# Multi-block network mixing differential attention, pooling, gated attention and MLPs

A Trainium2 kernel in Tile, and a series of changes to it. Each change is traced through the code, then its result is given.

The kernel handles 256 tokens of width 1024 as two halves `t` of 128 rows, through attention, feed-forward, pooling, gated linear attention and MLP blocks. Weights arrive through `Stream`: a fixed plan of blocks is emitted in order, `get` and `get32` emit until a wanted block exists, and `done` releases blocks and lets `pump` prefetch up to `R - SLACK` undone ones. Most weight products are sums of three matmuls on high and low parts; TensorE writes the PSUM tags "big", "mm" and "tr", and ScalarE and VectorE evacuate them. The attention loop is a software pipeline over (t, h) items, with its stages spread over several rounds. Data dependencies are tracked from code order, and each tag's slots pass from tile to tile in the order of first writes.

## The inputs

The reference program's inputs, by name, type and shape:

~~~text
x: float32 [1, 256, 1024]
c: float32 [1, 1024]
ctx: float32 [1, 256, 1024]
c_ctx: float32 [1024]
w_mod: float32 [2, 1024, 6144]
b_mod: float32 [2, 6144]
ln_g: float32 [2, 2, 1024]
ln_b: float32 [2, 2, 1024]
attn_w_qkv: float32 [1, 1024, 3072]
attn_lambda: float32 [1, 4, 64]
attn_subln_g: float32 [1, 128]
attn_w_o: float32 [1, 1024, 1024]
pool_w: float32 [1, 4, 256, 256]
pool_scale: float32 [1, 1024]
ffn_w_in: float32 [2, 1024, 5632]
ffn_w_out: float32 [2, 2816, 1024]
p_2: float32 [1, 1, 256, 256]
norm_mix_2: float32 [1, 1024]
w_in_2: float32 [1, 1024, 8208]
gla_gate_w2_2: float32 [1, 16, 512]
gla_gate_b_2: float32 [1, 512]
gla_out_norm_2: float32 [1, 4, 256]
moba_q_norm_2: float32 [1, 128]
moba_k_norm_2: float32 [1, 128]
w_branch_a_2: float32 [1, 1024, 1024]
w_branch_b_2: float32 [1, 1024, 1024]
w_out_2: float32 [1, 1024, 1024]
norm_mlp_2: float32 [1, 1024]
w_up_2: float32 [1, 1024, 4096]
w_down_2: float32 [1, 4096, 1024]
norm_ple_2: float32 [1, 1024]
w_ple_gate_2: float32 [1, 1024, 1024]
w_ple_2: float32 [1, 256, 1024]
~~~

## The kernel

This version passes the check below. Parts that the changes do not touch are left out, as marked.

~~~python
import math
from contextlib import ExitStack
import numpy as np
import concourse.bass as bass
import concourse.tile as tile
from concourse import mybir
from concourse._compat import with_exitstack
F32 = mybir.dt.float32
F32R = mybir.dt.float32r
BF16 = mybir.dt.bfloat16
U32 = mybir.dt.uint32
AF = mybir.ActivationFunctionType
OP = mybir.AluOpType
AX = mybir.AxisListType
PSUM = bass.MemoryType.PSUM
P = 128
D = 1024
T = 256
KD = D // P
DFF = 2816
DMLP = 4096
BW = 1024
ALPHA = 4.0 ** 0.25
LN_EPS = 1e-5
RMS_EPS = 1e-6
LAM_INIT = 0.8 - 0.6 * math.exp(-0.3 * 0)
HEADS = 8
GH = 4
POOL_WINDOWS = (2, 4, 8, 16)
NEG = -1e30
R = 8
RAW = 11
SLACK = 1
ACT_T = (0, 1, 2, 3)
NAT = 0
NQ = 1
NV = 10
NB = 12
XL = 9
W0 = 7
W1 = 67
W2 = 16
W3 = 40
TK8 = dict(WO=7, W2=5)
XM = 1
HN = (0, 1)
PS = (2, 2, 3, 3)
WOK = {0: (0, 1), 1: (2, 3), 3: (4, 5, 6, 7)}
ATS = {0: 3, 2: 4, 6: 4, 10: 4, 16: 2, 17: 7, 18: 1}
VAT = (0, 2, 6, 10)
TK = (2, 2, 2, 1)
GT = 4
GF = ()
WOF = (1,)
F32B = ("PT", "PLE", "PW")
KW = dict(a=5, b=0, c=0)
XR = (6, 6)
MQ = 6
BA = 6
UPM = 8
F32K = (0, 1, 2, 3, 4)
VM = (1, 1, 1, 6, 0, 0, 0, 0)
EN = (0, 2, 0)
FFN_CHUNKS = [(0, 512), (512, 512), (1024, 512), (1536, 256), (1792, 512), (2304, 512)]
U_COLS = dict(gq=(0, 512), gk=(512, 512), gv0=(1024, 512), gv1=(1536, 512), gr0=(2064, 512), gr1=(2576, 512),
              mq0=(3088, 512), mq1=(3600, 512), mk0=(4112, 512), mk1=(4624, 512), mv0=(5136, 512), mv1=(5648, 512),
              ga0=(6160, 512), ga1=(6672, 512), gb0=(7184, 512), gb1=(7696, 512))
U_ORDER = ["mq0", "mq1", "mk0", "mk1", "mv0", "mv1", "gq", "gk", "gv0", "gv1", "gb0", "gb1"]
U_ORDER2 = ["ga0", "ga1", "gr0", "gr1"]
def nblocks(key, src, row0, rows, col0, width):
    per = BW // width
    return [("w", key + (i,), src, row0 + i * per * P, per, col0, width) for i in range(rows // (per * P))]
def make_plan():
# ... lines 74 to 76 left out
    def weave(ws, ms):
        out, n = [], 0
        for i, w in enumerate(ws):
            out.append(w)
            while n < len(ms) and (n + 1) * len(ws) <= (i + 1) * len(ms):
                out.append(ms[n])
                n += 1
        return out + ms[n:]
# ... lines 85 to 133 left out
PRM = {}
# ... lines 135 to 139 left out
PRM_W = _o
CST = {}
# ... lines 142 to 145 left out
CST_W = _o
# ... lines 147 to 153 left out
def body(ctx: ExitStack, tc: tile.TileContext, wst, prm, cst, cst2, poolp, xT_d, cT_d, x_d, head, lam_d,
# ... lines 155 to 157 left out
    V, A, G, TE = nc.vector, nc.scalar, nc.gpsimd, nc.tensor
    uid = [0]
    def nm(s):
        uid[0] += 1
        return f"{s}_{uid[0]}"
    class Pool:
        def __init__(self, name, bufs=1, space=None):
            kw = {} if space is None else dict(space=space)
            self.cm = tc.tile_pool(name=name, bufs=bufs, **kw)
            self.p = self.cm.__enter__()
        def t(self, shape, tag, dt=F32, bufs=None):
            kw = {} if bufs is None else dict(bufs=bufs)
            return self.p.tile(shape, dt, tag=tag, name=nm(tag), **kw)
        def close(self):
            self.cm.__exit__(None, None, None)
# ... lines 173 to 178 left out
    def big():
        return pp.t([P, 1024], "big")
    def mmt():
        return pp.t([P, 512], "mm")
    def trt():
        return pp.t([P, 512], "tr")
    def keep(n):
        if n:
            ps = trt()
            for _ in range(n):
                TE.matmul(ps, crow[:, 0:P], crow[:, 0:512], start=True, stop=True)
    def small(w=4):
        return cp.t([P, w], f"st{w}", bufs=8)
# ... lines 192 to 200 left out
    def prmc(n):
        return prm_s[:, PRM[n][0]:PRM[n][1]]
    ident = cst_s[:, 0:128]
    plan = make_plan()
    def is32(key):
        return key[0] in F32B or (key[0] == "WO" and key[1] // 4 in WOF) or (
            key[0] == "G" and key[2] == 0 and key[1] in GF)
    class Stream:
# ... lines 209 to 266 left out
        def pump(self, mods=1):
            if self.hold:
                return
            while self.ne < len(plan):
                if plan[self.ne][0] == "m":
                    if mods == 0:
                        break
                    mods -= 1
                elif self.nw >= self.ndone + R - SLACK:
                    break
                self.emit()
        def step(self, n):
            while n and self.ne < len(plan):
                if plan[self.ne][0] != "m" and self.nw >= self.ndone + R - SLACK:
                    break
                self.emit()
                n -= 1
        def get32(self, key):
            while key not in self.raw32:
                self.emit()
            return self.raw32[key]
        def get(self, key):
            while key not in self.tiles:
                self.emit()
            return self.tiles[key]
        def done(self, *keys):
            for key in keys:
                if key in self.raw32:
                    del self.raw32[key]
                    continue
                del self.tiles[key]
                self.ndone += 1
                self.pump()
# ... lines 300 to 303 left out
        def mods(self, l, nbs):
            while not all((l, nb) in self.mods_done for nb in nbs):
                self.emit()
    st = Stream()
    cur = {}
    def mmN(ps, lh, keys, width=512, off=0, cols=None, mid={}):
        per = BW // width
        cols = cols or width
        n = len(keys)
        for i, key in enumerate(keys):
            w32 = st.get32(key) if is32(key) else None
            hi, lo = st.get(key) if w32 is None else (None, None)
            for j in range(per):
                k = i * per + j
                if k in mid:
                    mid[k]()
                if w32 is not None:
                    TE.matmul(ps, lh(k), w32[:, j * width + off:j * width + off + cols], start=k == 0,
                              stop=i == n - 1 and j == per - 1)
                    continue
                sl = slice(j * width + off, j * width + off + cols)
                h, l = lh(k)
                s = k == 0
                e = i == n - 1 and j == per - 1
                TE.matmul(ps, h, hi[:, sl], start=s, stop=False)
                TE.matmul(ps, h, lo[:, sl], start=False, stop=False)
                TE.matmul(ps, l, hi[:, sl], start=False, stop=e)
    def mmK(halves, lh, key, first, last):
        if is32(key):
            w = st.get32(key)
            for f in range(2):
                TE.matmul(halves[f], lh, w[:, f * 512:(f + 1) * 512], start=first, stop=last)
            return
        h, l = lh
        hi, lo = st.get(key)
        for w, b in ((hi, 0), (lo, 1)):
            for f in range(2):
                TE.matmul(halves[f], h, w[:, f * 512:(f + 1) * 512], start=first and b == 0, stop=False)
        for f in range(2):
            TE.matmul(halves[f], l, hi[:, f * 512:(f + 1) * 512], start=False, stop=last)
# ... lines 344 to 355 left out
    def halves(ps):
        return [ps[:, 0:512], ps[:, 512:1024]]
    def xlh(t):
        return lambda k: (xTh[:, k, t * P:(t + 1) * P], xTl[:, k, t * P:(t + 1) * P])
    def mkey(k, n):
        return [k + (i,) for i in range(n)]
    def rstd(ss, n, eps, w):
        v = small(w)
        V.tensor_scalar(v, ss, 1.0 / n, eps, op0=OP.mult, op1=OP.add)
# ... lines 365 to 384 left out
    def tok():
        return a1.t([P, D], "tok", bufs=3)
# ... lines 387 to 422 left out
    def k_lo(k, xi):
        for s_, (dh, dl) in enumerate(((hch, hcl), (xTh, xTl))):
            V.tensor_tensor(dl[:, k], xi[:, s_], dh[:, k].bitcast(F32), op=OP.subtract)
# ... lines 426 to 522 left out
    def two(ps):
        return [(ps[0], 0, 512), (ps[1], 512, 512)]
# ... lines 525 to 587 left out
    def at_exp(i):
        t, h = items[i]
        ps, sm, o_ = state.pop(i), pairs[i // 2], i % 2
        pr = [a2.t([P, 512], "p0", bufs=4), a2.t([P, 512], "p1", bufs=3)]
        A.activation(pr[0], ps[:, 0], AF.Exp, bias=sm[:, 2 * o_:2 * o_ + 1],
                     accum_out=ssum[t, h // 4][:, h % 4:h % 4 + 1])
        A.activation(pr[1], ps[:, 1], AF.Exp, bias=sm[:, 2 * o_ + 1:2 * o_ + 2], accum_out=sm[:, 4 + o_:5 + o_])
        state[i] = pr
    def at_small(i):
        t, h = items[i]
        sm = pairs[i // 2]
        V.reciprocal(sm[:, 6:8], sm[:, 4:6])
        V.scalar_tensor_tensor(sm[:, 6:8], sm[:, 6:8], nlam, ssum[t, h // 4][:, h % 4:h % 4 + 2],
                               op0=OP.mult, op1=OP.mult)
    def at_mix(i):
        pr = state[i]
        V.scalar_tensor_tensor(pr[0], pr[1], pairs[i // 2][:, 6 + i % 2:7 + i % 2], pr[0], op0=OP.mult, op1=OP.add)
        state[i] = pr[0]
    def at_tr(i):
        p0 = state.pop(i)
        ps = trt()
        for j in range(4):
            TE.transpose(ps[:, j * P:(j + 1) * P], p0[:, j * P:(j + 1) * P], ident)
        aT = a2.t([P, 512], "aT", bufs=2)
        A.activation(aT, ps, AF.Copy)
        state[i] = aT
    def at_av(i):
        t, h = items[i]
        aT = state.pop(i)
        g = (t, h // 4)
        if h % 4 == 0:
            ops[g] = mmt()
            ss[g] = small(4)
        ps = ops[g][:, (h % 4) * P:(h % 4 + 1) * P]
        for j in range(4):
            TE.matmul(ps, aT[:, j * P:(j + 1) * P], vv[:, j, h * P:(h + 1) * P], start=j == 0, stop=j == 3)
        if g == (1, 1):
            A.activation(a2.t([P, P], "jk1"), ps, AF.Square, accum_out=ss[g][:, h % 4:h % 4 + 1])
        elif h % 4 == 3:
            sq[g] = a2.t([P, 512], "jk")
            A.activation(sq[g], ops[g], AF.Square)
    def at_norm(g):
        v, r = small(4), small(4)
        if g in sq:
            V.tensor_reduce(ss[g], sq.pop(g).rearrange("p (h d) -> p h d", d=P), AX.X, OP.add)
        V.scalar_tensor_tensor(v, ssum[g], LN_EPS, ssum[g], op0=OP.mult, op1=OP.mult)
        V.scalar_tensor_tensor(v, ss[g], 1.0 / 128, v, op0=OP.mult, op1=OP.add)
        G.tensor_tensor(r, v, half_e[:, :4], op=OP.pow)
        rr[g] = r
    def at_norm2(g):
        o = a2.t([P, 512], "osb", bufs=2)
        V.tensor_tensor(o.rearrange("p (h d) -> p h d", d=P), ops[g].rearrange("p (h d) -> p h d", d=P),
                        rr[g].unsqueeze(2).to_broadcast([P, 4, P]), op=OP.mult)
        osb[g] = o
# ... lines 642 to 645 left out
    def tr_half(src, f, t, dh, dl, cols=None, pool=None, scalars=None, f32=False):
        ps = trt()
        for j in range(4):
            TE.transpose(ps[:, j * P:(j + 1) * P], src[:, j * P:(j + 1) * P], ident)
        oh = dh[:, 4 * f:4 * f + 4, t * P:(t + 1) * P]
        ol = dl[:, 4 * f:4 * f + 4, t * P:(t + 1) * P]
        pv = ps.rearrange("p (k t) -> p k t", t=P)
        if cols is None:
            if f32:
                A.activation(o32[:, :, t * P:(t + 1) * P], pv, AF.Copy, scale=scalars)
            else:
                split_evac(pv, oh, ol, scalars)
            return
        gc, bc = cols
        if bc is None:
            gj = [gc[:, 4 * f + j:4 * f + j + 1] for j in range(4)]
            for j in range(4):
                A.activation(oh[:, j], pv[:, j], AF.Copy, scale=gj[j])
            for j in range(4):
                V.scalar_tensor_tensor(ol[:, j], pv[:, j], gj[j], oh[:, j].bitcast(F32), op0=OP.mult, op1=OP.subtract)
            return
        tmp = pool.t([P, 4, P], "tev", bufs=2)
        xf[t, f] = tmp
        for j in range(4):
            k = 4 * f + j
            if j in ACT_T:
                A.activation(tmp[:, j], pv[:, j], AF.Identity, scale=gc[:, k:k + 1], bias=bc[:, k:k + 1])
            else:
                V.tensor_scalar(tmp[:, j], pv[:, j], gc[:, k:k + 1], bc[:, k:k + 1], op0=OP.mult, op1=OP.add)
        split_evac(tmp, oh, ol)
    def tr_evac(src, t, *a, **kw):
        for f in range(2):
            tr_half(src[:, 512 * f:512 * f + 512], f, t, *a, **kw)
# ... lines 679 to 681 left out
    def olh(t):
        return lambda k: o32[:, k % 4, t * P:(t + 1) * P] if k // 4 in WOF else xlh(t)(k)
    def wo0(ks):
        if not wps:
            wps.append(big())
        for k in ks:
            mmK(halves(wps[0]), olh(0)(k), ("WO", k), k == 0, k == KD - 1)
    def col_row(col, r=None):
        if r is None:
            r = row()
        for f in range(2):
            ps = trt()
            for j in range(4):
                k = 4 * f + j
                TE.transpose(ps[:, j * P:(j + 1) * P], col[:, k:k + 1].to_broadcast([P, P]), ident)
            A.activation(r[:, f * 512:(f + 1) * 512], ps, AF.Copy)
        return r
    def mcol(l, i, one=False):
# ... lines 700 to 709 left out
    def load_x():
        xa_, s_ = b1.t([P, 2, D], "xa"), b1.t([P, 2, D], "s")
        xa.extend([xa_[:, 0], xa_[:, 1]])
        s.extend([s_[:, 0], s_[:, 1]])
        for t in range(2):
            nc.sync.dma_start(xa[t], x_d[t * P:(t + 1) * P])
    def scale_x(t):
        A.activation(xa[t], xa[t], AF.Copy, scale=ALPHA)
    def at_half(n):
        t, f = items[n][0], items[n][1] // 4
        tr_half(osb[t, f], f, t, xTh, xTl, scalars=sub, f32=f in WOF)
    for i in range(n_it + 4):
        g5, g6, g7 = [items[i - n] if n <= i < n_it + n and (i - n) % 4 == 3 else None for n in (5, 6, 7)]
        last = i == n_it + 3
        if i == XL:
            load_x()
        if i == XL + 5 or i == XL + 6:
            scale_x(i - XL - 5)
        if i == n_it:
            g1c = mcol(0, 2)
        if i < n_it:
            at_scores(i)
        if 3 <= i < n_it + 3:
            at_tr(i - 3)
        if i < n_it:
            at_exp(i)
        if g7:
            at_half(i - 7)
        if i >= 4:
            at_av(i - 4)
        if i % 2 == 0 and 2 <= i < n_it + 2:
            at_small(i - 2)
        if 2 <= i < n_it + 2:
            at_mix(i - 2)
        if g6:
            at_norm2((g6[0], g6[1] // 4))
        if g5:
            at_norm((g5[0], g5[1] // 4))
        if last:
            at_norm((1, 1))
        st.step(ATS.get(i, 0))
        for tt in range(4):
            if VAT[tt] == i:
                v_proj(1, tt)
        if i - n_it in WOK:
            wo0(WOK[i - n_it])
        if i == n_it + 2:
            col_row(g1c, s[1])
        if last:
            at_norm2((1, 1))
            at_half(n_it - 1)
    st.hold = False
    st.pump()
    a2.close()
    at.close()
    pw = []
    br = Pool("br")
    pmat = br.t([P, 2, 4, 136], "pmat")
    hx = [bp.t([P, D], f"pw{t}") for t in range(2)]
    def row():
        return br.t([P, D], "row", bufs=6)
    def ln_rows(i, mul):
        out_ = []
        for src in (ln_g, ln_b):
            r = row()
            A.dma_start(r, src[i:i + 1].to_broadcast([P, D]))
            out_.append(r)
        return out_ + [mul]
    def mod_cols(l, which, ln):
        sh, sc = mcol(l, 0 + 3 * which), mcol(l, 1 + 3 * which, True)
        g = cp.t([P, 8], "Gc", bufs=3)
        b = cp.t([P, 8], "Bc", bufs=3)
        V.tensor_tensor(g, sc, prmc("lng")[:, 8 * ln:8 * ln + 8], op=OP.mult)
        V.tensor_tensor(b, sc, prmc("lnb")[:, 8 * ln:8 * ln + 8], op=OP.mult)
        V.tensor_tensor(b, b, sh, op=OP.add)
        return g, b
    def ln_a(t, ps, grow):
        sm = small(4)
        for f in range(2):
            fs = slice(f * 512, f * 512 + 512)
            V.tensor_tensor(s[t][:, fs], ps[:, fs], grow[:, fs], op=OP.mult)
            V.scalar_tensor_tensor(s[t][:, fs], s[t][:, fs], 1.0, xa[t][:, fs], op0=OP.mult, op1=OP.add,
                                   accum_out=sm[:, f:f + 1])
        V.tensor_scalar(sm[:, 1:2], sm[:, 0:1], sm[:, 1:2], -1.0 / D, op0=OP.add, op1=OP.mult)
        A.activation(ps, s[t], AF.Square, bias=sm[:, 1:2], accum_out=sm[:, 2:3])
        return sm
    def ln_p(t, ps):
# ... lines 797 to 800 left out
        return sm
    def ln_core(t, ps, grow, fill=None):
        sm = ln_p(t, ps) if grow is None else ln_a(t, ps, grow)
        if fill is not None:
            fill()
        r = rstd(sm[:, 2:3], D, LN_EPS, 1)
        V.tensor_scalar(s[t], s[t], sm[:, 1:2], r, op0=OP.add, op1=OP.mult)
    def ln_out(t, ps, grow, dst, g, b, mid=lambda f: None):
        sm = ln_a(t, ps, grow)
        V.scalar_tensor_tensor(dst, s[t], sm[:, 1:2], g, op0=OP.add, op1=OP.mult)
        r = rstd(sm[:, 2:3], D, LN_EPS, 1)
        for f in range(2):
            fs = slice(f * 512, f * 512 + 512)
            V.scalar_tensor_tensor(dst[:, fs], dst[:, fs], r, b[:, fs], op0=OP.mult, op1=OP.add)
            mid(f)
        return sm[:, 1:2], r
    def ln_norm(t, mr):
        nmr = small(1)
        V.tensor_tensor(nmr, mr[0], mr[1], op=OP.mult)
        A.activation(s[t], s[t], AF.Identity, scale=mr[1], bias=nmr)
    def next_xa(t, rows, parts=(0, 1)):
        d = xa[t]
        if 0 in parts:
            V.scalar_tensor_tensor(d, s[t], rows[2], rows[0], op0=OP.mult, op1=OP.mult)
        if 1 in parts:
            V.scalar_tensor_tensor(d, rows[1], rows[2], d, op0=OP.mult, op1=OP.add)
    def linK8(name, lh_of, mid0, after0, mid1, after1, ps0=None):
        if ps0 is not None:
            mid0()
        else:
            ps0 = big()
            for k in range(KD):
                mmK(halves(ps0), lh_of(0)(k), (name, k), k == 0, k == KD - 1)
                if k == 4:
                    mid0()
        after0(ps0)
        ps1 = big()
        for k in range(KD):
            if k == TK8[name]:
                mid1()
                keys = [(name, q) for q in range(k, KD)]
                mmK_tail(halves(ps1), [lh_of(1)(q) for q in range(k, KD)], keys)
                st.done(*keys[:2])
                st.hold = True
                st.done(*keys[2:])
                break
            mmK(halves(ps1), lh_of(1)(k), (name, k), k == 0, False)
            st.done((name, k))
            if name == "WO" and k == 3:
                st.hold = True
        after1(ps1)
        st.hold = False
        st.pump()
    def ffn(l, fp, x1_ready, after0, mid1, after1, mid):
        J = len(FFN_CHUNKS)
        ops_ = None
        hT = {}
        hs = {}
        def gu(j, t, which, ps, mid={}):
            c0, w = FFN_CHUNKS[j]
            n = D * w // (P * BW)
            lh = xlh(t)
            if is32((which, l, j)):
                lh = lambda k: xf[t, k // 4][:, k % 4]
            mmN(ps[:, :w], lh, mkey((which, l, j), n), width=w, mid=mid)
        def do_g(j, t):
            ps = mmt()
            gu(j, t, "G", ps)
            w = FFN_CHUNKS[j][1]
            h = fp.t([P, 512], f"h{t}", bufs=2)
            A.activation(h[:, :w], ps[:, :w], AF.Silu)
            hs[j, t] = h
        def do_u(j, t, mid={}):
            ps = mmt()
            gu(j, t, "U", ps, mid)
            w = FFN_CHUNKS[j][1]
            h = hs[j, t]
            V.tensor_tensor(h[:, :w], h[:, :w], ps[:, :w], op=OP.mult)
        def fin(j, which):
            c0, w = FFN_CHUNKS[j]
            st.done(*mkey((which, l, j), D * w // (P * BW)))
        def tr(j, t):
            w = FFN_CHUNKS[j][1]
            n = w // P
            h = hs.pop((j, t))
            ps = trt()
            for i in range(n):
                TE.transpose(ps[:, i * P:(i + 1) * P], h[:, i * P:(i + 1) * P], ident)
            hh = fp.t([P, 4, P], f"hh{t}", F32R, bufs=2)
            hl = fp.t([P, 4, P], f"hl{t}", F32R, bufs=2)
            pv = ps.rearrange("p (k t) -> p k t", t=P)[:, :n]
            split_evac(pv, hh[:, :n], hl[:, :n])
            hT[j, t] = (hh, hl)
        def o(j, t, done):
            n = FFN_CHUNKS[j][1] // P
            hh, hl = hT.pop((j, t))
            if j == J - 1:
                keys = [("O", l, j, i) for i in range(n)]
                mmK_tail(halves(ops_[t]), [(hh[:, i], hl[:, i]) for i in range(n)], keys)
                if done:
                    st.done(*keys[:HN[l]])
                    st.hold = True
                    st.done(*keys[HN[l]:])
                return
            for i in range(n):
                mmK(halves(ops_[t]), (hh[:, i], hl[:, i]), ("O", l, j, i), j == 0 and i == 0, False)
                if done:
                    st.done(("O", l, j, i))
        for j in range(J):
            if j == 0:
# ... lines 911 to 927 left out
                fin(j, "U")
            if j in mid:
                mid[j]()
            if j < J - 1:
                if j > 0:
                    o(j - 1, 0, False)
                tr(j, 0)
                if j > 0:
                    o(j - 1, 1, True)
                    tr(j, 1)
            else:
                tr(j, 0)
                if l == 1:
                    st.get(("O", l, j, FFN_CHUNKS[j][1] // P - 1))
                o(j - 1, 0, False)
                tr(j, 1)
                o(j, 0, False)
                if l == 0:
                    for b in range(2):
                        st.prescale(("PW", b))
                after0(ops_[0])
                if l == 0:
                    st.hold = True
                o(j - 1, 1, True)
                mid1()
                o(j, 1, True)
                after1(ops_[1])
                if l == 1:
                    st.hold = False
                    st.pump()
    fp = Pool("fp")
    def core(t):
        def f(ps):
            ln_core(t, ps, cur["grow"], lambda: st.step(2 * t))
        return f
    def x_t(t):
        def f():
            tr_evac(s[t], t, xTh, xTl, cur["cols"], fp)
        return f
    def mid_xa():
        for t in range(2):
            next_xa(t, cur["rows"])
    def wo_mid():
        cur["cols"] = mod_cols(0, 1, 0)
        cur["rows"] = ln_rows(0, ALPHA)
    wo_t0 = x_t(0)
    cur["grow"] = s[1]
    linK8("WO", olh, wo_mid, core(0), wo_t0, core(1), wps[0])
    nx = {}
    def mid_g2c():
        nx["g2c"] = mcol(0, 5)
        nx["rows"] = ln_rows(1, ALPHA)
        A.dma_start(pmat, poolp)
    def mid_g2r():
        nx["g2"] = col_row(nx["g2c"])
    def mid_gb():
        nx["gb"] = mod_cols(1, 0, 1)
        g1p = cp.t([P, 8], "g1p")
        V.tensor_tensor(g1p, mcol(1, 2), prmc("psc"), op=OP.mult)
        nx["g1p"] = g1p
    def mid_gbr():
        nx["G"], nx["B"] = col_row(nx["gb"][0]), col_row(nx["gb"][1])
        cur["grow"] = col_row(nx["g1p"])
        nx["cols"] = mod_cols(1, 1, 2)
    mrs = {}
    pb = []
    def pooled(t, ibs):
        if not pb:
            pb.extend([mmt(), mmt()] + halves(big()))
        for ib in ibs:
            o_ = (ib % 2) * T + (0 if t == 0 else 120)
            TE.matmul(pb[ib // 2][:, o_:o_ + 136], hx[t][:, ib * P:(ib + 1) * P], pmat[:, t, ib // 2, :],
                      start=t == 0 and ib % 2 == 0, stop=t == 1, skip_group_check=True)
    def ac0(t):
        def f(ps):
            if t == 1:
                pooled(0, range(8))
                keep(KW["a"])
            mrs[t] = ln_out(t, ps, nx["g2"], hx[t], nx["G"], nx["B"],
                            lambda f: pooled(1, range(4 * f, 4 * f + 4)) if t == 1 else None)
        return f
    def mid_pool():
        ln_norm(0, mrs[0])
        next_xa(0, nx["rows"])
        st.step(PS[0])
# ... lines 1013 to 1079 left out
    def mid1_c():
        nx["g2c"] = mcol(1, 5)
        nx["rows"] = ln_rows(3, 1.0)
# ... lines 1083 to 1098 left out
        def f(ps):
            st.step(fill[0])
            ln_out(t, ps, nx["g2"], xa[t], nx["rows"][0], nx["rows"][1])
            st.step(fill[1])
            rms_core(t, fill=fill[2])
        return f
    def rx_t(t, gcols):
        tr_evac(s[t], t, xTh, xTl, (gcols, None))
# ... lines 1107 to 1134 left out
    def c2c(n):
        o_ = CST2["tri"][0]
        a, b = CST2[n]
        return c2d[:, a:b] if b <= o_ else c2[:, a - o_:b - o_]
    def proj(c, t, fin, mid={}):
        ps = mmt()
        mmN(ps, xlh(t), mkey((c,), 4), mid=mid)
        if fin:
            st.done(*mkey((c,), 4))
        return ps
    qk_wait = []
    def qk_evac(c, t, ps):
        m = mo.t([P, 512], "mt", bufs=3)
        A.activation(m, ps, AF.Copy)
        sm = small(4)
        for j in range(4):
            jk = mo.t([P, P], "jk", bufs=2)
            A.activation(jk, ps[:, j * P:(j + 1) * P], AF.Square, accum_out=sm[:, j:j + 1])
        r = rstd(sm, 128, RMS_EPS, 4)
        mvw = m.rearrange("p (h d) -> p h d", d=P)
        V.tensor_tensor(mvw, mvw, r.unsqueeze(2).to_broadcast([P, 4, P]), op=OP.mult)
        qk_wait.append((c, t, m))
    def qk_tr():
        c, t, m = qk_wait.pop(0)
        ps = trt()
        for j in range(4):
            TE.transpose(ps[:, j * P:(j + 1) * P], m[:, j * P:(j + 1) * P], ident)
        dst, g = (qT, mqs) if c[1] == "q" else (kT2, prmc("mkg"))
        h0 = 4 * int(c[2])
        V.tensor_scalar(dst[:, h0:h0 + 4, t * P:(t + 1) * P], ps.rearrange("p (h t) -> p h t", t=P), g, None,
                        op0=OP.mult)
    seq = [("mq0", 0), ("mq1", 0), ("mq0", 1), ("mq1", 1), ("mk0", 0), ("mk0", 1), ("mk1", 0), ("mk1", 1)]
    for i, (c, t) in enumerate(seq):
        if i == 2 and MQ == 8:
            rx_t(1, prmc("nmix"))
        ps = proj(c, t, t == 1, {MQ: lambda: rx_t(1, prmc("nmix"))} if i == 1 else {})
        qk_evac(c, t, ps)
        if i >= 2:
            qk_tr()
    mo_o = {}
    mo_sum = {}
    mo_st = {}
    groups = [(0, g) for g in range(2)] + [(1, g) for g in range(4)]
    def mo_s(t, g):
        nh, nk = (4, 128) if t == 0 else (2, 256)
        if g == 0:
            mo_sum[t] = small(8)
        ps = trt()
        sc = mo.t([P, 512], "sc", bufs=2)
        mx = small(4)
        dd = c2c("d0") if t == 0 else c2c("d1")
        for j in range(nh):
            h = nh * g + j
            TE.matmul(ps[:, j * nk:(j + 1) * nk], qT[:, h, t * P:(t + 1) * P], kT2[:, h, 0:nk], start=True, stop=True)
        for j in range(nh):
            h = nh * g + j
            sl = slice(j * nk, (j + 1) * nk)
            V.scalar_tensor_tensor(sc[:, sl], dd, 2.0 ** -(h + 1), ps[:, sl], op0=OP.mult, op1=OP.add)
        V.tensor_reduce(mx[:, :nh], sc.rearrange("p (h k) -> p h k", k=nk), AX.X, OP.max, negate=True)
        for j in range(nh):
            h = nh * g + j
            sl = slice(j * nk, (j + 1) * nk)
            A.activation(sc[:, sl], sc[:, sl], AF.Exp, bias=mx[:, j:j + 1], accum_out=mo_sum[t][:, h:h + 1])
        mo_st[t, g] = sc
    def mo_t(t, g):
        sc = mo_st.pop((t, g))
        ps = trt()
        for j in range(4):
            TE.transpose(ps[:, j * P:(j + 1) * P], sc[:, j * P:(j + 1) * P], ident)
        pT = mo.t([P, 512], "pT", bufs=2)
        A.activation(pT, ps, AF.Copy)
        mo_st[t, g] = pT
    def mo_av(t, g):
        pT = mo_st.pop((t, g))
        nh, nk = (4, 1) if t == 0 else (2, 2)
        if g == 0:
            mo_o[t] = big()
        for j in range(nh):
            h = nh * g + j
            for i in range(nk):
                o_ = (j * nk + i) * P
                TE.matmul(mo_o[t][:, h * P:(h + 1) * P], pT[:, o_:o_ + P], mv[:, i, h * P:(h + 1) * P],
                          start=i == 0, stop=i == nk - 1)
        if h == HEADS - 1:
# ... lines 1219 to 1222 left out
    side = []
    steps = []
    for i in range(len(groups) + 2):
        if i < len(groups):
            steps.append(lambda i=i: mo_s(*groups[i]))
        if 1 <= i <= len(groups):
            steps.append(lambda i=i: mo_t(*groups[i - 1]))
        if i >= 2:
            steps.append(lambda i=i: mo_av(*groups[i - 2]))
    seq = [(c, t) for c in ("mv0", "mv1", "gq", "gk", "gv0", "gv1") for t in range(2)]
    per = -(-len(steps) // 9)
    for i, (c, t) in enumerate(seq):
        ps = proj(c, t, t == 1 and c[:2] != "mv")
        dst = dict(mv=mv, gv=gv, gq=gq, gk=gk)[c[:2]][:, t]
        if c[2:]:
            dst = dst[:, 512 * int(c[2]):512 * int(c[2]) + 512]
        A.activation(dst, ps, AF.Copy)
        if t == 1 and c[:2] == "mv":
            st.done(*mkey((c,), 4))
        while qk_wait:
            qk_tr()
        if i >= 2:
            for _ in range(per):
                if steps:
                    steps.pop(0)()
    while steps:
        steps.pop(0)()
    mo.close()
    g2 = Pool("g2")
    obT = [g2.t([P, KD, T], f"obT{i}", F32R) for i in range(2)]
    tr_evac(s[0], 0, *obT)
# ... lines 1254 to 1259 left out
    G.memset(glT[32:33], 1.0)
    qkd = g2.t([P, 2, GH, T], "qkd")
    qd, kd = qkd[:, 0], qkd[:, 1]
    AT = [gq[:, t].rearrange("p (h t) -> p h t", t=P) for t in range(2)]
    la = [g2.t([P, 512], f"la{t}") for t in range(2)]
    dec = [g2.t([P, GH, 2], f"dec{t}") for t in range(2)]
    eb = {}
    go = {}
    def tmp():
        return g2.t([P, 512], "gtmp", bufs=GT)
    def g_lr():
        ps = mmt()
        wlh, wll = st.get(("LR",))
        for k in range(KD):
            for n, (a, b) in enumerate(((wlh, xTh), (wll, xTh), (wlh, xTl))):
# ... lines 1275 to 1277 left out
        A.activation(glT[:16], ps[:16, :T], AF.Copy)
    def g_z(t):
        ps = trt()
        TE.matmul(ps, glT[:, t * P:(t + 1) * P], w2b, start=True, stop=True)
        e = tmp()
        A.activation(e, ps, AF.Abs)
        A.activation(e, e, AF.Exp, scale=-1.0)
        A.activation(e, e, AF.Ln, bias=1.0)
        V.scalar_tensor_tensor(la[t], ps, 0.0, e, op0=OP.min, op1=OP.subtract)
    def g_b(t):
        ps = trt()
        for h in range(GH):
            TE.matmul(ps[:, h * P:(h + 1) * P], la[t][:, h * P:(h + 1) * P], c2c("tri"), start=True, stop=True)
        e1, e2 = tmp(), tmp()
        A.activation(e1, ps, AF.Exp)
        A.activation(e2, ps, AF.Exp, scale=-1.0)
        V.tensor_copy(dec[t], e1.rearrange("p (h t) -> p h t", t=P)[:, :, 63::64])
        eb[t] = (e1, e2)
    def g_kl(t):
        ps = trt()
        TE.matmul(ps, c2c("stri"), la[t], start=True, stop=True)
        A.activation(la[t], ps, AF.Exp)
    def g_qk(t):
        e1, e2 = eb[t]
        for src, e, dst in ((gq, e1, qd), (gk, e2, kd)):
            ps = trt()
            for h in range(GH):
                TE.transpose(ps[:, h * P:(h + 1) * P], src[:, t, h * P:(h + 1) * P], ident)
            pv, ev = ps.rearrange("p (h t) -> p h t", t=P), e.rearrange("p (h t) -> p h t", t=P)
            d = dst[:, :, t * P:(t + 1) * P]
            if src is gq:
                V.scalar_tensor_tensor(d, pv, 128.0 ** -0.5, ev, op0=OP.mult, op1=OP.mult)
            else:
                V.tensor_tensor(d, pv, ev, op=OP.mult)
        V.tensor_tensor(gk[:, t], gk[:, t], la[t], op=OP.mult)
        V.memset(gq[:, t], 0.0)
    def g_a(t):
        ps = trt()
        for h in range(GH):
            TE.matmul(ps[:, h * P:(h + 1) * P], kd[:, h, t * P:(t + 1) * P], qd[:, h, t * P:(t + 1) * P],
                      start=True, stop=True)
        for h in range(GH):
            V.copy_predicated(AT[t][:, h], c2c("msk").bitcast(U32), ps[:, h * P:(h + 1) * P])
    gst = {}
    def g_kv(h):
        S = g2.t([P, 3, T], "gst", bufs=2)
        gst[h] = S
        dsts, pk = [], [trt(), trt()]
        for c in range(3):
            t, o_ = c // 2, (c % 2) * 64
            dsts.append(pk[c % 2][:, t * T:t * T + T])
            TE.matmul(dsts[c], gk[o_:o_ + 64, t, h * P:(h + 1) * P], gv[o_:o_ + 64, t, h * T:(h + 1) * T],
                      start=True, stop=True)
        for c, dst in enumerate(dsts):
            t = c // 2
            if c == 0:
                V.tensor_copy(S[:, 0], dst)
            else:
                V.scalar_tensor_tensor(S[:, c], S[:, c - 1], dec[t][:, h, c % 2:c % 2 + 1], dst, op0=OP.mult, op1=OP.add)
    def g_o(t, h):
        if h == 0:
            go[t] = big()
        ps = go[t][:, h * T:(h + 1) * T]
        TE.matmul(ps, AT[t][:, h], gv[:, t, h * T:(h + 1) * T], start=True, stop=False, skip_group_check=True)
        for c in range(2):
            n = 2 * t + c
            if n == 0:
                continue
            TE.matmul(ps[64 * c:64 * c + 64], qd[:, h, t * P + 64 * c:t * P + 64 * c + 64], gst[h][:, n - 1],
                      start=False, stop=c == 1, skip_group_check=True)
    def g_fin(t):
        sm = small(4)
        jk = tmp()
        for h in range(GH):
            A.activation(jk[:, :T], go[t][:, h * T:(h + 1) * T], AF.Square, accum_out=sm[:, h:h + 1])
        r = rstd(sm, T, RMS_EPS, 4)
        for h in range(GH):
            sl = slice(h * T, (h + 1) * T)
            V.scalar_tensor_tensor(gs[t][:, sl], go[t][:, sl], r[:, h:h + 1], gs[t][:, sl], op0=OP.mult, op1=OP.mult)
    g_lr()
    tr_evac(s[1], 1, *obT)
    seq = [("gb0", 0), ("gb0", 1), ("gb1", 0), ("gb1", 1), ("bb0", 0), ("bb0", 1), ("bb1", 0), ("bb1", 1),
           ("ga0", 0), ("ga0", 1), ("ga1", 0), ("ga1", 1), ("gr0", 0), ("gr1", 0), ("gr0", 1), ("gr1", 1)]
    steps = [lambda: (g_z(0), g_z(1)), lambda: g_b(0), lambda: (g_b(1), g_kl(0)), lambda: (g_kl(1), g_qk(0)),
             lambda: g_qk(1), lambda: (g_a(0), g_a(1)), lambda: g_kv(0)]
    for h in range(GH):
        def head(h=h):
            g_o(0, h)
            g_o(1, h)
            if h < GH - 1:
                g_kv(h + 1)
        steps.append(head)
    def oblh(t):
        return lambda k: (obT[0][:, k, t * P:(t + 1) * P], obT[1][:, k, t * P:(t + 1) * P])
    for i, (c, t) in enumerate(seq):
        f = int(c[2])
        if (c, t) == ("gr1", 1):
            tr_evac(gs[0], 0, xTh, xTl)
        sl = slice(512 * f, 512 * f + 512)
        if c == "ga0" and t == 0:
            gs_, ta_ = g2.t([P, 2, D], "obT0"), g2.t([P, 2, D], "obT1")
            gs, ta = [gs_[:, 0], gs_[:, 1]], [ta_[:, 0], ta_[:, 1]]
        if c[:2] == "bb":
            ps = mmt()
            mmN(ps, oblh(t), mkey(("bb", f), 4))
            if t == 1:
                st.done(*mkey(("bb", f), 4))
            V.scalar_tensor_tensor(tb[t][:, sl], tb[t][:, sl], 1.0, ps, op0=OP.add, op1=OP.mult)
        else:
            ps = proj(c, t, t == 1)
            if c[:2] == "gb":
                A.activation(tb[t][:, sl], ps, AF.Tanh, scale=0.5)
            elif c[:2] == "ga":
                A.activation(ta[t][:, sl], ps, AF.Tanh, scale=0.5)
            else:
                e = tmp()
                A.activation(e, ps, AF.Tanh, scale=0.5)
                V.scalar_tensor_tensor(gs[t][:, sl], e, 1.0, ps, op0=OP.add, op1=OP.mult)
                V.tensor_tensor(gs[t][:, sl], gs[t][:, sl], gon[:, sl], op=OP.mult)
        for f_ in steps[i:i + 1]:
            f_()
        if (c, t) == ("gr1", 0):
            g_fin(0)
    g_fin(1)
    yT = [g2.t([P, KD, T], "obT0", F32R), g2.t([P, KD, T], "qkd", F32R)]
    for i, (f, t) in enumerate([(0, 0), (1, 0), (0, 1), (1, 1)]):
        sl = slice(512 * f, 512 * f + 512)
        if i == 2 and BA == 8:
            tr_evac(gs[1], 1, xTh, xTl)
        ps = mmt()
        mmN(ps, xlh(t), mkey(("ba", f), 4), mid={BA: lambda: tr_evac(gs[1], 1, xTh, xTl)} if i == 1 else {})
        if t == 1:
            st.done(*mkey(("ba", f), 4))
        V.scalar_tensor_tensor(ta[t][:, sl], ta[t][:, sl], 1.0, ps, op0=OP.add, op1=OP.mult)
        V.tensor_tensor(ta[t][:, sl], ta[t][:, sl], tb[t][:, sl], op=OP.add)
        if i == 2:
            tr_evac(ta[0], 0, *yT, scalars=0.5)
    def rcore(t):
        def f(ps):
            rms_core(t, ps)
        return f
    linK8("W2", lambda t: (lambda k: (yT[0][:, k, t * P:(t + 1) * P], yT[1][:, k, t * P:(t + 1) * P])), lambda: tr_evac(ta[1], 1, *yT, scalars=0.5), rcore(0), lambda: rx_t(0, prmc("nmlp")), rcore(1))
    g2.close()
    gl.close()
    fp = Pool("fp3")
    J = DMLP // 512
    hs, hT = {}, {}
    ops_ = [big(), big()]
    def up(j, t, mid={}):
        ps = mmt()
        mmN(ps, xlh(t), mkey(("UP", j), 4), mid=mid)
        if t == 1 and j:
            st.done(*mkey(("UP", j), 4))
        h = fp.t([P, 512], f"h{t}", bufs=2)
        A.activation(h, ps, AF.Relu)
        V.tensor_tensor(h, h, h, op=OP.mult)
        if t == 1 and not j:
            st.done(*mkey(("UP", j), 4))
        hs[j, t] = h
    def trm(j, t):
        h = hs.pop((j, t))
        ps = trt()
        for i in range(4):
            TE.transpose(ps[:, i * P:(i + 1) * P], h[:, i * P:(i + 1) * P], ident)
        hh = fp.t([P, 4, P], f"hh{t}", F32R, bufs=2)
        hl = fp.t([P, 4, P], f"hl{t}", F32R, bufs=2)
        split_evac(ps.rearrange("p (k t) -> p k t", t=P), hh, hl)
        hT[j, t] = (hh, hl)
    def down(j, t, done):
        hh, hl = hT.pop((j, t))
        if j == J - 1:
            keys = [("DN", j, i) for i in range(4)]
            mmK_tail(halves(ops_[t]), [(hh[:, i], hl[:, i]) for i in range(4)], keys)
            if done:
                st.done(*keys[:2])
                st.hold = True
                st.done(*keys[2:])
            return
        for i in range(4):
            mmK(halves(ops_[t]), (hh[:, i], hl[:, i]), ("DN", j, i), j == 0 and i == 0, False)
            if done:
                st.done(("DN", j, i))
    up(0, 0, {UPM: lambda: rx_t(1, prmc("nmlp"))})
    if UPM == 8:
        rx_t(1, prmc("nmlp"))
    up(0, 1)
    trm(0, 0)
    trm(0, 1)
    for j in range(1, J):
        up(j, 0)
        up(j, 1)
        if j < J - 1:
            down(j - 1, 0, False)
            trm(j, 0)
            down(j - 1, 1, True)
            trm(j, 1)
        else:
            trm(j, 0)
            st.get(("DN", j, 3))
            down(j - 1, 0, False)
            trm(j, 1)
            down(j, 0, False)
            rcore(0)(ops_[0])
            down(j - 1, 1, True)
            rx_t(0, prmc("nple"))
            down(j, 1, True)
            rcore(1)(ops_[1])
    st.hold = False
    st.pump()
    for i, (f, t) in enumerate([(0, 0), (1, 0), (0, 1), (1, 1)]):
        sl = slice(512 * f, 512 * f + 512)
# ... lines 1489 to 1491 left out
        for q in range(n):
            w = 512 // n
            ps = mmt()[:, :w]
            mmN(ps, xlh(t), mkey(("PG", f), 4), off=q * w, cols=w)
            sl = slice(512 * f + q * w, 512 * f + q * w + w)
            e = fp.t([P, 512], "sg", bufs=2)[:, :w]
# ... lines 1498 to 1505 left out
def consts():
# ... lines 1507 to 1509 left out
    colp = np.tile(np.arange(64, dtype=f), rows)
# ... lines 1511 to 1560 left out
    def cols(a):
        return a.reshape(-1, P).T
# ... lines 1563 to 1566 left out
    def fT(a):
        return a.T.reshape(-1, P, a.shape[0]).transpose(1, 0, 2)
# ... lines 1569 to 1578 left out
def kernel(**inputs):
# ... lines 1580 to 1584 left out
    for i, a in enumerate(pack(inp)):
        a = np.ascontiguousarray(a)
        arrays[f"in_{i}_dram"] = a
        args.append(nc.dram_tensor(f"in_{i}_dram", a.shape, mybir.dt.from_np(a.dtype), kind="ExternalInput").ap())
    args.append(nc.dram_tensor("out_0_dram", (T, D), F32, kind="ExternalOutput").ap())
# ... lines 1590 to 1594 left out
~~~

## The check

Each version is built for the chip and then run in the instruction-level simulator with its race detector on. The run must end, and the outputs must be finite and agree with the reference within bounds. A version can fail by a data race (a PSUM bank conflict among them), a semaphore race, a deadlock, NaN or inf, wrong values, a read of memory that it has not written, or a refusal by the build. The simulator fills memory that was never written with NaN and refuses most reads of bytes that still belong to an earlier tile. Tile gives a tile its slot at its first write; tiles of one tag take their slots in the order in which the code first writes them, while other ready work may be reordered; a deadlock over slots is found when the kernel is built.

## Change 1, to the kernel above

~~~diff
--- before.py
+++ after.py
@@ -37,16 +37,16 @@
 NV = 10
 NB = 12
 XL = 9
-W0 = 7
-W1 = 67
+W0 = 4
+W1 = 64
 W2 = 16
 W3 = 40
 TK8 = dict(WO=7, W2=5)
 XM = 1
 HN = (0, 1)
 PS = (2, 2, 3, 3)
-WOK = {0: (0, 1), 1: (2, 3), 3: (4, 5, 6, 7)}
-ATS = {0: 3, 2: 4, 6: 4, 10: 4, 16: 2, 17: 7, 18: 1}
+WOK = {0: (0, 1), 1: (2, 3), 2: (4, 5), 3: (6, 7)}
+ATS = {0: 3, 2: 3, 6: 4, 10: 4, 12: 1, 14: 1, 16: 1, 17: 5, 18: 1, 19: 1}
 VAT = (0, 2, 6, 10)
 TK = (2, 2, 2, 1)
 GT = 4
@@ -622,7 +622,7 @@
         for j in range(4):
             TE.matmul(ps, aT[:, j * P:(j + 1) * P], vv[:, j, h * P:(h + 1) * P], start=j == 0, stop=j == 3)
         if g == (1, 1):
-            A.activation(a2.t([P, P], "jk1"), ps, AF.Square, accum_out=ss[g][:, h % 4:h % 4 + 1])
+            A.activation(a2.t([P, 512], "jk")[:, :P], ps, AF.Square, accum_out=ss[g][:, h % 4:h % 4 + 1])
         elif h % 4 == 3:
             sq[g] = a2.t([P, 512], "jk")
             A.activation(sq[g], ops[g], AF.Square)
@@ -719,7 +719,7 @@
         t, f = items[n][0], items[n][1] // 4
         tr_half(osb[t, f], f, t, xTh, xTl, scalars=sub, f32=f in WOF)
     for i in range(n_it + 4):
-        g5, g6, g7 = [items[i - n] if n <= i < n_it + n and (i - n) % 4 == 3 else None for n in (5, 6, 7)]
+        g5, g6 = [items[i - n] if n <= i < n_it + n and (i - n) % 4 == 3 else None for n in (5, 6)]
         last = i == n_it + 3
         if i == XL:
             load_x()
@@ -733,8 +733,6 @@
             at_tr(i - 3)
         if i < n_it:
             at_exp(i)
-        if g7:
-            at_half(i - 7)
         if i >= 4:
             at_av(i - 4)
         if i % 2 == 0 and 2 <= i < n_it + 2:
@@ -758,6 +756,8 @@
         if last:
             at_norm2((1, 1))
             at_half(n_it - 1)
+        if g6:
+            at_half(i - 6)
     st.hold = False
     st.pump()
     a2.close()
@@ -846,8 +846,8 @@
                 break
             mmK(halves(ps1), lh_of(1)(k), (name, k), k == 0, False)
             st.done((name, k))
-            if name == "WO" and k == 3:
-                st.hold = True
+        if name == "WO":
+            keep(KW["c"])
         after1(ps1)
         st.hold = False
         st.pump()
@@ -937,8 +937,6 @@
                     tr(j, 1)
             else:
                 tr(j, 0)
-                if l == 1:
-                    st.get(("O", l, j, FFN_CHUNKS[j][1] // P - 1))
                 o(j - 1, 0, False)
                 tr(j, 1)
                 o(j, 0, False)
@@ -958,7 +956,7 @@
     fp = Pool("fp")
     def core(t):
         def f(ps):
-            ln_core(t, ps, cur["grow"], lambda: st.step(2 * t))
+            ln_core(t, ps, cur["grow"])
         return f
     def x_t(t):
         def f():
@@ -969,8 +967,9 @@
             next_xa(t, cur["rows"])
     def wo_mid():
         cur["cols"] = mod_cols(0, 1, 0)
+    def wo_t0():
         cur["rows"] = ln_rows(0, ALPHA)
-    wo_t0 = x_t(0)
+        x_t(0)()
     cur["grow"] = s[1]
     linK8("WO", olh, wo_mid, core(0), wo_t0, core(1), wps[0])
     nx = {}
@@ -1179,7 +1178,7 @@
         nh, nk = (4, 128) if t == 0 else (2, 256)
         if g == 0:
             mo_sum[t] = small(8)
-        ps = trt()
+        ps = mmt()
         sc = mo.t([P, 512], "sc", bufs=2)
         mx = small(4)
         dd = c2c("d0") if t == 0 else c2c("d1")
@@ -1232,13 +1231,15 @@
     seq = [(c, t) for c in ("mv0", "mv1", "gq", "gk", "gv0", "gv1") for t in range(2)]
     per = -(-len(steps) // 9)
     for i, (c, t) in enumerate(seq):
-        ps = proj(c, t, t == 1 and c[:2] != "mv")
-        dst = dict(mv=mv, gv=gv, gq=gq, gk=gk)[c[:2]][:, t]
-        if c[2:]:
-            dst = dst[:, 512 * int(c[2]):512 * int(c[2]) + 512]
-        A.activation(dst, ps, AF.Copy)
-        if t == 1 and c[:2] == "mv":
-            st.done(*mkey((c,), 4))
+        ps = proj(c, t, t == 1)
+        if c[:2] == "mv":
+            A.activation(mv[:, t, 512 * int(c[2]):512 * int(c[2]) + 512], ps, AF.Copy)
+        elif c == "gq":
+            A.activation(gq[:, t], ps, AF.Copy)
+        elif c == "gk":
+            A.activation(gk[:, t], ps, AF.Copy)
+        else:
+            A.activation(gv[:, t, 512 * int(c[2]):512 * int(c[2]) + 512], ps, AF.Copy)
         while qk_wait:
             qk_tr()
         if i >= 2:
@@ -1358,15 +1359,10 @@
     tr_evac(s[1], 1, *obT)
     seq = [("gb0", 0), ("gb0", 1), ("gb1", 0), ("gb1", 1), ("bb0", 0), ("bb0", 1), ("bb1", 0), ("bb1", 1),
            ("ga0", 0), ("ga0", 1), ("ga1", 0), ("ga1", 1), ("gr0", 0), ("gr1", 0), ("gr0", 1), ("gr1", 1)]
-    steps = [lambda: (g_z(0), g_z(1)), lambda: g_b(0), lambda: (g_b(1), g_kl(0)), lambda: (g_kl(1), g_qk(0)),
-             lambda: g_qk(1), lambda: (g_a(0), g_a(1)), lambda: g_kv(0)]
-    for h in range(GH):
-        def head(h=h):
-            g_o(0, h)
-            g_o(1, h)
-            if h < GH - 1:
-                g_kv(h + 1)
-        steps.append(head)
+    steps = [lambda: (g_z(0), g_z(1)), lambda: g_b(0), lambda: g_b(1), lambda: (g_kl(0), g_kl(1)), lambda: g_qk(0), lambda: g_qk(1),
+             lambda: g_a(0), lambda: g_a(1), lambda: g_kv(0), lambda: g_kv(1), lambda: (g_o(0, 0), g_o(1, 0)), lambda: g_kv(2),
+             lambda: (g_o(0, 1), g_o(1, 1)), lambda: g_kv(3), lambda: (g_o(0, 2), g_o(1, 2)),
+             lambda: (g_o(0, 3), g_o(1, 3))]
     def oblh(t):
         return lambda k: (obT[0][:, k, t * P:(t + 1) * P], obT[1][:, k, t * P:(t + 1) * P])
     for i, (c, t) in enumerate(seq):
@@ -1394,9 +1390,12 @@
                 A.activation(e, ps, AF.Tanh, scale=0.5)
                 V.scalar_tensor_tensor(gs[t][:, sl], e, 1.0, ps, op0=OP.add, op1=OP.mult)
                 V.tensor_tensor(gs[t][:, sl], gs[t][:, sl], gon[:, sl], op=OP.mult)
-        for f_ in steps[i:i + 1]:
-            f_()
+        for _ in range(1 + (1 < i < 6)):
+            if steps:
+                steps.pop(0)()
         if (c, t) == ("gr1", 0):
+            while steps:
+                steps.pop(0)()
             g_fin(0)
     g_fin(1)
     yT = [g2.t([P, KD, T], "obT0", F32R), g2.t([P, KD, T], "qkd", F32R)]
@@ -1426,13 +1425,11 @@
     def up(j, t, mid={}):
         ps = mmt()
         mmN(ps, xlh(t), mkey(("UP", j), 4), mid=mid)
-        if t == 1 and j:
+        if t == 1:
             st.done(*mkey(("UP", j), 4))
         h = fp.t([P, 512], f"h{t}", bufs=2)
         A.activation(h, ps, AF.Relu)
         V.tensor_tensor(h, h, h, op=OP.mult)
-        if t == 1 and not j:
-            st.done(*mkey(("UP", j), 4))
         hs[j, t] = h
     def trm(j, t):
         h = hs.pop((j, t))
@@ -1473,7 +1470,6 @@
             trm(j, 1)
         else:
             trm(j, 0)
-            st.get(("DN", j, 3))
             down(j - 1, 0, False)
             trm(j, 1)
             down(j, 0, False)
~~~

The change rebundles the kernel's schedule: weight prefetch and hold points, at_half, at_av's scratch tag, WO's row loads, mo_s's PSUM tag, the step lists and several st.done and st.get calls. Two things are to be checked: whether the at_half and wo0 order lets WO read finished xTh, xTl and o32, and whether at_av's "jk" writes and at_norm's "st4" writes can proceed in code order without a cycle.

`at_half(i - 6)` now ends rounds 9, 13 and 17, after that round's `at_norm2` has written its `osb`; the same three groups used to be transposed in rounds 10, 14 and 18. `wo0` still reads k 0 to 3 in rounds 16 and 17, and takes k 4 to 7 in rounds 18 and 19. Only (1, 1) is transposed later, and `olh(0)` reads t = 0. WO's first pass sees finished data.

In round 15, `at_av(11)` fills the third group's `sq[g]`, tag "jk", one slot. Its reader is the `V.tensor_reduce` in `at_norm`, reached through `g5` in round 16. `at_av(12)` stands earlier in round 16; its Square now first-writes a new "jk" tile and, by `accum_out`, the "st4" tile `ss[g]` of (1, 1).

The Square waits for the "jk" slot, which only that `tensor_reduce` frees. The `tensor_reduce` makes the first write of the third group's `ss[g]`, also "st4". Its turn in that tag follows the Square's, however many of the 8 slots are free. Each waits for the other: the build deadlocks.

Verdict: it deadlocks.

Result: the version deadlocked.

~~~text
DeadlockException: Deadlock detected!
Tile raw_378_1524 (needed by I-1525, InstDMACopy from kernel.py::220) is waiting for a slot of tag 'raw' of pool 'rg' (bufs=11); all of that tag's slots are held by raw_255_1050, raw_282_1164, raw_283_1167, raw_284_1170, raw_285_1173, raw_319_1312, raw_320_1315, raw_323_1321, raw_326_1327, raw_347_1413, raw_363_1472.
Tile jk_375_1512 (needed by I-1513, InstActivation from kernel.py::625) is waiting for a slot of tag 'jk' of pool 'a2' (bufs=1); all of that tag's slots are held by jk_369_1494.
If the tiles on a line above must be live at the same time, raise bufs= for their tag or give some of them another tag.
  line 1586, in kernel: with tile.TileContext(nc) as tc:
~~~

## Change 2, to the kernel above

~~~diff
--- before.py
+++ after.py
@@ -1426,13 +1426,11 @@
     def up(j, t, mid={}):
         ps = mmt()
         mmN(ps, xlh(t), mkey(("UP", j), 4), mid=mid)
-        if t == 1 and j:
+        if t == 1:
             st.done(*mkey(("UP", j), 4))
         h = fp.t([P, 512], f"h{t}", bufs=2)
         A.activation(h, ps, AF.Relu)
         V.tensor_tensor(h, h, h, op=OP.mult)
-        if t == 1 and not j:
-            st.done(*mkey(("UP", j), 4))
         hs[j, t] = h
     def trm(j, t):
         h = hs.pop((j, t))
@@ -1473,7 +1471,6 @@
             trm(j, 1)
         else:
             trm(j, 0)
-            st.get(("DN", j, 3))
             down(j - 1, 0, False)
             trm(j, 1)
             down(j, 0, False)
~~~

The change makes up release its "UP" blocks before the Relu and square for j == 0 as well, and removes the early st.get of ("DN", j, 3) in the last round. Two things are to be checked: whether the work pumped by the earlier st.done can be ordered ahead of h's first write without a deadlock, and whether the last "DN" blocks get ring slots while down(j - 1, 1, True) is pending.

`up(0, 1)` now calls `st.done` on four ("UP", 0) keys straight after `mmN`. Each adds 1 to `ndone` and lets `pump` emit weight blocks as far as `nw` = `ndone + 7`. A pumped block thus reuses the slot of a released block, whose matmuls for both t already stand in the code. The ("UP", 0) matmuls among them need xTh and xTl, completed by `rx_t(1, prmc("nmlp"))` between the two `up` calls, and never `h`. `h` is the first "h1" tile, with `bufs=2`, so the Relu waits for `ps` and for no other "h1" tile. Pumped work may sit ahead of it on ScalarE, a strict FIFO according to the Trainium skill's page "PSUM — Partial Sum Buffer"; that delays the Relu, but nothing the pumped work waits for lies behind it.

At j = 7, `up(7, 1)` has released the last "UP" blocks, and "DN" 0 to 5 were released in earlier rounds. Undone are four ("DN", 6) blocks and the four ("DN", 7) blocks now being fetched: 8, equal to R. `down(6, 0, False)` and `trm(7, 1)` release nothing, so moving the fetch past them changes no count. The eighth block takes a released slot and does not need `down(6, 1, True)`.

Verdict: it passes the check.

Result: the version passed the check.

## Change 3, to the kernel above

~~~diff
--- before.py
+++ after.py
@@ -1358,15 +1358,10 @@
     tr_evac(s[1], 1, *obT)
     seq = [("gb0", 0), ("gb0", 1), ("gb1", 0), ("gb1", 1), ("bb0", 0), ("bb0", 1), ("bb1", 0), ("bb1", 1),
            ("ga0", 0), ("ga0", 1), ("ga1", 0), ("ga1", 1), ("gr0", 0), ("gr1", 0), ("gr0", 1), ("gr1", 1)]
-    steps = [lambda: (g_z(0), g_z(1)), lambda: g_b(0), lambda: (g_b(1), g_kl(0)), lambda: (g_kl(1), g_qk(0)),
-             lambda: g_qk(1), lambda: (g_a(0), g_a(1)), lambda: g_kv(0)]
-    for h in range(GH):
-        def head(h=h):
-            g_o(0, h)
-            g_o(1, h)
-            if h < GH - 1:
-                g_kv(h + 1)
-        steps.append(head)
+    steps = [lambda: (g_z(0), g_z(1)), lambda: g_b(0), lambda: g_b(1), lambda: (g_kl(0), g_kl(1)), lambda: g_qk(0), lambda: g_qk(1),
+             lambda: g_a(0), lambda: g_a(1), lambda: g_kv(0), lambda: g_kv(1), lambda: (g_o(0, 0), g_o(1, 0)), lambda: g_kv(2),
+             lambda: (g_o(0, 1), g_o(1, 1)), lambda: g_kv(3), lambda: (g_o(0, 2), g_o(1, 2)),
+             lambda: (g_o(0, 3), g_o(1, 3))]
     def oblh(t):
         return lambda k: (obT[0][:, k, t * P:(t + 1) * P], obT[1][:, k, t * P:(t + 1) * P])
     for i, (c, t) in enumerate(seq):
@@ -1394,9 +1389,12 @@
                 A.activation(e, ps, AF.Tanh, scale=0.5)
                 V.scalar_tensor_tensor(gs[t][:, sl], e, 1.0, ps, op0=OP.add, op1=OP.mult)
                 V.tensor_tensor(gs[t][:, sl], gs[t][:, sl], gon[:, sl], op=OP.mult)
-        for f_ in steps[i:i + 1]:
-            f_()
+        for _ in range(1 + (1 < i < 6)):
+            if steps:
+                steps.pop(0)()
         if (c, t) == ("gr1", 0):
+            while steps:
+                steps.pop(0)()
             g_fin(0)
     g_fin(1)
     yT = [g2.t([P, KD, T], "obT0", F32R), g2.t([P, KD, T], "qkd", F32R)]
~~~

The change splits the gated-attention work into sixteen finer steps, runs two per projection for i from 2 to 5, and drains the remainder before g_fin(0). Two things are to be checked: whether each "gst" tile's g_o readers come early enough for the two slots to serve g_kv(2) and g_kv(3), and whether la, gk, gq and the "gtmp" tiles in eb are each read before being overwritten or released.

The pops run steps 0 and 1 at i = 0 and 1, steps 2 to 9 in pairs at i = 2 to 5, then one per projection, ending at i = 11. `g_kv(0)` and `g_kv(1)` take the two "gst" slots at i = 5. `g_o(0, 0)` and `g_o(1, 0)` read `gst[0]` at i = 6, before `g_kv(2)` at i = 7; the h = 1 pair reads `gst[1]` at i = 8, before `g_kv(3)` at i = 9. Each reused slot has had its last reader, and all eight `g_o` calls precede `g_fin(0)` at i = 13.

`g_b(0)` and `g_b(1)` read `la` in steps 1 and 2; `g_kl` overwrites it in step 3, and `g_qk` reads the new value in steps 4 and 5. Each `g_qk` transposes `gq[:, t]` and `gk[:, t]` before zeroing the one and scaling the other, and `g_a` and `g_kv` follow. "gtmp" has `GT = 4` slots: the two `g_z` tiles die in step 0, and the four `eb` tiles fill the slots until `g_qk`. The next `tmp()` comes at i = 12.

Verdict: it passes the check.

Result: the version passed the check.

## Change 4, to the kernel above

~~~diff
--- before.py
+++ after.py
@@ -719,7 +719,7 @@
         t, f = items[n][0], items[n][1] // 4
         tr_half(osb[t, f], f, t, xTh, xTl, scalars=sub, f32=f in WOF)
     for i in range(n_it + 4):
-        g5, g6, g7 = [items[i - n] if n <= i < n_it + n and (i - n) % 4 == 3 else None for n in (5, 6, 7)]
+        g5, g6 = [items[i - n] if n <= i < n_it + n and (i - n) % 4 == 3 else None for n in (5, 6)]
         last = i == n_it + 3
         if i == XL:
             load_x()
@@ -733,8 +733,6 @@
             at_tr(i - 3)
         if i < n_it:
             at_exp(i)
-        if g7:
-            at_half(i - 7)
         if i >= 4:
             at_av(i - 4)
         if i % 2 == 0 and 2 <= i < n_it + 2:
~~~

The change removes g7 from the attention loop together with the at_half(i - 7) call it guarded, leaving the at_half(n_it - 1) call under last. Two things are to be checked: whether every (t, f) half of osb is transposed into xTh, xTl or o32 before wo0 and linK8 read it, and whether each "osb" tile has had all its needed reads when its slot is reused.

`g7` was set in rounds 10, 14 and 18, for `at_half(3)`, `at_half(7)` and `at_half(11)`. The call that stays, `at_half(n_it - 1)`, handles (1, 1): f = 1 is in `WOF`, so `tr_half` fills `o32[:, :, t * P:(t + 1) * P]` for t = 1, columns 128 to 255. In round 19 `WOK` runs `wo0` for k = 4 to 7, where `olh(0)` hands `mmK` the slice `o32[:, k % 4, 0:128]`. `tr_half` is the only printed writer of `o32`, and no call with t = 0 and f = 1 is left. These matmuls read columns that nothing has written.

Rounds 16 and 17 carry a second fault: k = 0 to 3 come from xTh and xTl, which still hold the earlier operand that `k_lo` works on. That memory is written, so it gives wrong sums without stopping the run.

The four "osb" tiles share two slots. Three of them now have no reader and are free after their write, so slot reuse holds while their contents are lost. The run stops at `o32`.

Verdict: it reads memory that it has not written, or goes out of bounds.

Result: the version read memory that it had not written, or went out of bounds.

~~~text
RuntimeError: Attempt to read data for sbuf tensor pw0_236_977 (id: 213) accessed memory that's uninitialized
~~~
